# A change to a kernel

A Trainium2 kernel in Tile. Each change is traced through the code before it is run; then its result is given, and at the end why.

## The inputs

From the reference program:

~~~python
D_MODEL = 1024
BATCH = 1
SEQ = 256
DEPTH = 2
CHUNK = 64
HEAD_DIM = 64
ROT_DIM = HEAD_DIM // 4
ROPE_THETA = 500000.0
N_HEADS_A = 6
N_HEADS_B = 5
N_HEADS_C = 5
WIDTH_A = N_HEADS_A * HEAD_DIM
WIDTH_B = N_HEADS_B * HEAD_DIM
WIDTH_C = N_HEADS_C * HEAD_DIM
MIX_WIDTH = WIDTH_A + WIDTH_B + WIDTH_C
IDX_HEADS = 8
IDX_DIM = 64
TOPK_MAX = 256
PREV_CHUNKS = 8
BAND = (PREV_CHUNKS + 1) * CHUNK
REL_CLIP = 128
Q_BLOCK = 128
N_BRANCH = 3
FFN_HIDDEN = -(-8 * D_MODEL // (3 * 256)) * 256
RMS_EPS = 1e-6
FORGET_BIAS_LO = 2.0
FORGET_BIAS_HI = 6.0
SPLIT_SIZES = (WIDTH_A, WIDTH_A, WIDTH_A, IDX_HEADS * IDX_DIM, IDX_DIM, IDX_HEADS,
               3 * WIDTH_B, 3 * WIDTH_C, N_HEADS_C, N_BRANCH * D_MODEL)
IN_WIDTH = sum(SPLIT_SIZES)
kernel_name = 'hybrid_gated_streaming_encoder'
_drawn_inputs = setup_inputs
def setup_inputs(seed: int = 0) -> dict:
    key = jax.random.key(seed)
    ks = jax.random.split(key, 16)
    f32 = jnp.float32
    D = D_MODEL
    nrm = jax.random.normal
    x = nrm(ks[0], (BATCH, SEQ, D), f32)
    c = nrm(ks[1], (BATCH, D), f32)
    offset = jax.random.randint(ks[2], (BATCH, 1), 0, 4096, dtype=jnp.int32)
    positions = offset + jnp.arange(SEQ, dtype=jnp.int32)[None, :]
    ada_w = 0.5 * D ** -0.5 * nrm(ks[3], (DEPTH, D, 6 * D), f32)
    ada_b = 0.01 * nrm(ks[4], (DEPTH, 6 * D), f32)
    norm1_g = 1.0 + 0.05 * nrm(ks[5], (DEPTH, D), f32)
    w_in = D ** -0.5 * nrm(ks[6], (DEPTH, D, IN_WIDTH), f32)
    f_off = sum(SPLIT_SIZES[:8])
    forget_b = jax.random.uniform(ks[7], (DEPTH, N_HEADS_C), f32, FORGET_BIAS_LO, FORGET_BIAS_HI)
    b_in = (0.01 * nrm(ks[8], (DEPTH, IN_WIDTH), f32)).at[:, f_off:f_off + N_HEADS_C].add(forget_b)
    rel_bias = 0.5 * nrm(ks[9], (DEPTH, N_HEADS_B, 2 * REL_CLIP + 1), f32)
    w_branch = WIDTH_B ** -0.5 * nrm(ks[10], (DEPTH, MIX_WIDTH, D), f32)
    w_out = D ** -0.5 * nrm(ks[11], (DEPTH, D, D), f32)
    norm2_g = 1.0 + 0.05 * nrm(ks[12], (DEPTH, D), f32)
    w_ffn_in = D ** -0.5 * nrm(ks[13], (DEPTH, D, 2 * FFN_HIDDEN), f32)
    w_ffn_out = FFN_HIDDEN ** -0.5 * nrm(ks[14], (DEPTH, FFN_HIDDEN, D), f32)
    final_g = 1.0 + 0.05 * nrm(ks[15], (D,), f32)
    return {'x': x, 'c': c, 'positions': positions, 'ada_w': ada_w, 'ada_b': ada_b,
            'norm1_g': norm1_g, 'w_in': w_in, 'b_in': b_in, 'rel_bias': rel_bias,
            'w_branch': w_branch, 'w_out': w_out, 'norm2_g': norm2_g,
            'w_ffn_in': w_ffn_in, 'w_ffn_out': w_ffn_out, 'final_g': final_g}
def setup_inputs(seed=0):
    import zlib
    import numpy as np
    out = dict(_drawn_inputs(seed))
    spreads = {}
    factors = {'ada_b': 3.546, 'norm1_g': 3.352, 'rel_bias': 2.782}
    for name, (base, spread) in spreads.items():
        noise = np.random.default_rng([zlib.crc32(name.encode()), seed]).standard_normal(out[name].shape)
        drawn = base * np.exp(spread * noise) if base else spread * noise
        out[name] = __import__('jax').numpy.asarray(drawn.astype(out[name].dtype))
    for name, factor in factors.items():
        out[name] = (out[name] * factor).astype(out[name].dtype)
    return out
~~~

## The kernel

This version passes the check below. Parts that the changes do not touch are left out, as marked.

~~~python
import math
from contextlib import ExitStack
import numpy as np
import concourse.bass as bass
import concourse.tile as tile
from concourse import mybir
from concourse._compat import with_exitstack
from concourse.masks import make_identity
F32 = mybir.dt.float32
F32R = mybir.dt.float32r
I32 = mybir.dt.int32
AF = mybir.ActivationFunctionType
OP = mybir.AluOpType
PSUM = bass.MemoryType.PSUM
P = 128
D = 1024
S = 256
T = 2
DEPTH = 2
KT = D // P
HD = 64
FFN = 2816
FKT = FFN // P
W_A, W_BC = 384, 320
H_A, H_BC = 6, 5
IN_WIDTH = 6733
EPS = 1e-6
TOPK = 64
ROT, HALF = 16, 8
MASKED = -1e30
NOT_ADMITTED = -3.0e38
TAKEN = -3.3e38
O_QA, O_KA, O_VA, O_QI, O_KI = 0, 384, 768, 1152, 1664
O_B, O_C, O_F, O_G = 1736, 2696, 3656, 3661
def _span(*pairs):
    return np.concatenate([np.arange(o, o + n) for o, n in pairs])
IN_BLOCKS = [
# ... lines 38 to 47 left out
BY_FEATURE = [n for n, _ in IN_BLOCKS if n[0] in "fg"]
BCOL, BROW = {}, {}
# ... lines 50 to 54 left out
N_BCOL = sum(len(c) for m, c in IN_BLOCKS if m in BCOL) // P
N_BROW = sum(len(c) for m, c in IN_BLOCKS if m in BROW)
FFN_BLOCKS = [(o, min(512, FFN - o)) for o in range(0, FFN, 512)]
FFN_OUT_UNITS = [(k0, 4, cb) for k0 in range(0, FKT - 6, 4) for cb in range(2)] + [
    (k0, n, cb) for cb in range(2) for k0, n in ((FKT - 6, 4), (FKT - 2, 2))]
ADA_ORDER = ["sc1", "sh1", "g1", "sc2", "sh2", "g2"]
ADA_COL = {"sh1": 0, "sc1": 1, "g1": 2, "sh2": 3, "sc2": 4, "g2": 5}
BRANCH_ROWS = [(0, W_A), (W_A, W_BC), (W_A + W_BC, W_BC)]
def _in_offsets():
    off, out = 0, []
    for _, cols in IN_BLOCKS:
        out.append(off)
        off += D * len(cols)
    return out, off
IN_OFF, IN_SIZE = _in_offsets()
@with_exitstack
def hybrid_encoder(ctx: ExitStack, tc: tile.TileContext, a):
    nc = tc.nc
    RAW_BUFS, SPLIT_BUFS = 4, 6
    const = ctx.enter_context(tc.tile_pool(name="const", bufs=1))
    mods = ctx.enter_context(tc.tile_pool(name="mods", bufs=2))
    rows = ctx.enter_context(tc.tile_pool(name="rows", bufs=1))
    rawp = ctx.enter_context(tc.tile_pool(name="rawp", bufs=RAW_BUFS))
    splitp = ctx.enter_context(tc.tile_pool(name="splitp", bufs=SPLIT_BUFS))
    work = ctx.enter_context(tc.tile_pool(name="work", bufs=2))
    small = ctx.enter_context(tc.tile_pool(name="small", bufs=4))
    psum = ctx.enter_context(tc.tile_pool(name="psum", bufs=1, space=PSUM))
    def ps_gemm(w):
        return psum.tile([P, 512], F32, tag="g", name="ps_g", bufs=4)[:, :w]
    def ps_x():
        return psum.tile([P, 512], F32, tag="x", name="ps_x", bufs=4)
    def flat(src, off, dims):
        return bass.AP(tensor=src.tensor, offset=src.offset + off, ap=dims)
    plan = []
    st_load, st_item, st_piece = [0], [0], [0]
    raws, ready = {}, []
    pieces_out, pieces_done = [0], [0]
    def emit_load(i):
        it = plan[i]
        if it[0] == "w":
            _, src, off, nk, w = it
        else:
            _, l, name, q = it
            src, nk, w = a["ada_w"], 4, 512
            off = ((l * 6 + ADA_ORDER.index(name)) * 4 + q) * P * 2048
        raw = rawp.tile([P, 4 * 512], F32, tag="raw", name="raw")
        nc.sync.dma_start(raw[:, :nk * w], flat(src, off, [[nk * w, P], [1, nk * w]]))
        raws[i] = raw
    raw_free = [0]
    def more_loads():
        while st_load[0] < len(plan) and st_load[0] < raw_free[0] + RAW_BUFS:
            emit_load(st_load[0])
            st_load[0] += 1
    def pump(limit=99):
        more_loads()
        while limit > 0 and st_item[0] < st_load[0] and pieces_out[0] - pieces_done[0] < SPLIT_BUFS:
            i = st_item[0]
            it = plan[i]
            limit -= 1
            if it[0] == "w":
                _, src, off, nk, w = it
                k = st_piece[0]
                n = min(2, nk - k)
                hi = splitp.tile([P, 2 * 512], F32R, tag="whi", name="whi")[:, :n * w]
                lo = splitp.tile([P, 2 * 512], F32R, tag="wlo", name="wlo")[:, :n * w]
                r = raws[i][:, k * w:(k + n) * w]
                nc.scalar.activation(hi, r, AF.Copy)
                nc.vector.tensor_sub(lo, r, hi.bitcast(F32))
                ready.append((hi.rearrange("p (k w) -> p k w", w=w), lo.rearrange("p (k w) -> p k w", w=w), n))
                pieces_out[0] += 1
                st_piece[0] = k + n
                if st_piece[0] < nk:
                    continue
                st_piece[0] = 0
                raw_free[0] += 1
            else:
                spawn(ada_mac(*it[1:], raws[i]))
            del raws[i]
            st_item[0] += 1
            more_loads()
    def get():
        while not ready:
            pump(1)
            if not ready:
                advance(urgent)
        return ready.pop(0)
    def done(n=1, more=True):
        pieces_done[0] += n
        if more:
            pump()
    WINDOW = 3
    clock = [0.0]
    queue, active, urgent = [], [], []
    def advance(gens):
        for e in list(gens):
            if clock[0] >= e[1]:
                try:
                    e[1] = clock[0] + next(e[0])
                except StopIteration:
                    gens.remove(e)
    def beat(ns):
        clock[0] += ns
        advance(urgent)
        while len(active) < WINDOW and queue and not (queue[0] is None and active):
            g = queue.pop(0)
            if g is not None:
                active.append([g, clock[0]])
        advance(active)
    def spawn(g, first=0.0):
        urgent.append([g, clock[0] + first])
    def drain(flag=None):
        while (queue or active or urgent) if flag is None else not flag():
            beat(1000.0)
    posi = const.tile([P, T], I32, name="posi")
    nc.scalar.dma_start(posi, a["posT"])
    cond = const.tile([P, D], F32, name="cond")
    nc.scalar.dma_start(cond, flat(a["c"], 0, [[0, P], [1, D]]))
    x_sb = []
    for t in range(T):
        xt = const.tile([P, D], F32, name=f"x{t}")
# ... lines 175 to 177 left out
    ident = const.tile([P, P], F32, name="ident")
    make_identity(nc, ident)
    adab = const.tile([P, DEPTH, 6, KT], F32, name="adab")
    nc.gpsimd.dma_start(adab, a["ada_bT"])
    ngain = const.tile([P, DEPTH, 2, KT], F32, name="ngain")
    nc.gpsimd.dma_start(ngain, a["norm_gT"])
    bcol = const.tile([P, DEPTH, N_BCOL], F32, name="bcol")
    nc.gpsimd.dma_start(bcol, a["b_col"])
    ones = const.tile([P, P], F32, name="ones")
    nc.vector.memset(ones, 1.0)
    neghalf = const.tile([P, 1], F32, name="neghalf")
    nc.vector.memset(neghalf, -0.5)
    tri = const.tile([P, P], F32, name="tri")
    causal = const.tile([P, 384], F32, name="causal")
    halfpi = const.tile([P, 1], F32, name="halfpi")
    cc = const.tile([P, T, ROT], F32, name="cc")
    sn = const.tile([P, T, HALF], F32, name="sn")
    nsn = const.tile([P, T, HALF], F32, name="nsn")
    def more_constants():
        nc.gpsimd.affine_select(out=tri, in_=ones, compare_op=OP.is_ge, fill=0.0, base=0,
                                pattern=[[1, P]], channel_multiplier=-1)
        nc.vector.memset(causal, 0.0)
        for o in (0, 256):
            nc.gpsimd.affine_select(out=causal[:, o:o + P], in_=causal[:, o:o + P], compare_op=OP.is_ge,
                                    fill=-MASKED, base=0, pattern=[[-1, P]], channel_multiplier=1)
    def rope_tables():
        nc.vector.memset(halfpi, math.pi / 2)
        inv = small.tile([P, HALF], F32, name="inv", bufs=1)
# ... lines 206 to 208 left out
        posf = small.tile([P, T], F32, name="posf", bufs=1)
        nc.vector.tensor_copy(posf, posi)
        r = small.tile([P, T, HALF], F32, name="ang", bufs=1)
# ... lines 212 to 214 left out
        k = small.tile([P, T, HALF], F32, name="kk", bufs=1)
        kh = small.tile([P, T, HALF], F32, name="kh", bufs=1)
# ... lines 217 to 233 left out
        nc.vector.tensor_scalar(nsn, sn, -1.0, None, op0=OP.mult)
    def mm3(ps, lh, ll, wh, wl, start, stop):
        nc.tensor.matmul(ps, lh, wh, start=start, stop=False)
        nc.tensor.matmul(ps, lh, wl, start=False, stop=False)
        nc.tensor.matmul(ps, ll, wh, start=False, stop=stop)
    hT = [const.tile([P, T, KT, P], F32R, name=f"hT{i}") for i in range(2)]
    def evac_split(ps, hi, lo):
        nc.scalar.activation(hi, ps, AF.Copy)
        nc.vector.tensor_sub(lo, ps, hi.bitcast(F32))
    mod, q_done = {}, [0]
    def ada_mac(l, name, q, r):
        if q == 0:
            mod[l, name] = mods.tile([P, KT], F32, tag="m" + name, name="m" + name)
# ... lines 247 to 262 left out
        if name[0] == "g" and q % 2:
            yield 3000
            if q == 1:
                mod[l, name + "row"] = rows.tile([P, D], F32, tag="grow", name="grow")
# ... lines 267 to 271 left out
    class Norm:
        def __init__(self, t, l=None, which=None):
            self.t, self.l, self.which = t, l, which
            self.sq = small.tile([P, 2], F32, name="sq")
            self.xn = work.tile([P, D], F32, tag="xn", name="xn")
        def square(self, cb):
            cs = slice(cb * 512, (cb + 1) * 512)
            nc.scalar.activation(self.xn[:, cs], x_sb[self.t][:, cs], AF.Square, accum_out=self.sq[:, cb:cb + 1])
        def rstd(self):
            v = small.tile([P, 1], F32, name="var")
            nc.gpsimd.tensor_tensor(v, self.sq[:, 0:1], self.sq[:, 1:2], op=OP.add)
            nc.gpsimd.tensor_scalar(v, v, 1.0 / D, EPS, op0=OP.mult, op1=OP.add)
            self.rs = small.tile([P, 1], F32, name="rs")
            nc.gpsimd.tensor_tensor(self.rs, v, neghalf, op=OP.pow)
        def scale(self, on_act=False):
            if on_act:
                nc.scalar.activation(self.xn, x_sb[self.t], AF.Copy, scale=self.rs)
            else:
                nc.vector.tensor_scalar(self.xn, x_sb[self.t], self.rs, None, op0=OP.mult)
        def transpose(self, g):
            ps = ps_x()
            for j in range(4):
                kt = g * 4 + j
                nc.tensor.transpose(ps[:, j * P:(j + 1) * P], self.xn[:, kt * P:(kt + 1) * P], ident)
            return ps
        def modulate(self, g, ps, on_act, h=None, part=(0, 4)):
            sc, sh = mod[self.l, f"sc{self.which}"], mod[self.l, f"sh{self.which}"]
            if h is None:
                h = work.tile([P, 512], F32, tag="h32", name="h32")
            for j in range(*part):
                kt = g * 4 + j
                js = slice(j * P, (j + 1) * P)
                if on_act:
                    nc.scalar.activation(h[:, js], ps[:, js], AF.Identity, bias=sh[:, kt:kt + 1],
                                         scale=sc[:, kt:kt + 1])
                else:
                    nc.vector.tensor_scalar(h[:, js], ps[:, js], sc[:, kt:kt + 1], sh[:, kt:kt + 1],
                                            op0=OP.mult, op1=OP.add)
            return h
        def split(self, g, h, part=(0, 4)):
            hi, lo = [v[:, self.t, g * 4 + part[0]:g * 4 + part[1], :].rearrange("p k q -> p (k q)") for v in hT]
            h = h[:, part[0] * P:part[1] * P]
            nc.scalar.activation(hi, h, AF.Copy)
            nc.vector.tensor_sub(lo, h, hi.bitcast(F32))
        def to_hT(self):
            ps = [self.transpose(g) for g in range(2)]
            h = [self.modulate(g, ps[g], g == 0) for g in range(2)]
            for g in range(2):
                self.split(g, h[g])
    def piece_mm(ps, t, kt0, pc, last, act=hT, beats=True):
        wh, wl, n = pc
        for k in range(n):
            kt = kt0 + k
            for tt in ((0, 1) if t is None else (t,)):
                mm3(ps[tt], act[0][:, tt, kt, :], act[1][:, tt, kt, :], wh[:, k], wl[:, k],
                    start=(kt == 0), stop=(kt == last))
            if beats:
                beat((3 if t is not None else 6) * wh.shape[2] * 0.42)
    def block(w):
        ps = [ps_gemm(w) for _ in range(T)]
        for p in range(4):
            piece_mm(ps, None, 2 * p, get(), KT - 1)
            done()
        return ps
    def mm3_T(ps, f, wh, wl, ah, al, start, stop):
        c = slice(f * P, (f + 1) * P)
        first = start and f % 2 == 0
        nc.tensor.matmul(ps, wh[:, c], ah, start=first, stop=False, skip_group_check=True)
        nc.tensor.matmul(ps, wh[:, c], al, start=False, stop=False, skip_group_check=True)
        nc.tensor.matmul(ps, wl[:, c], ah, start=False, stop=stop, skip_group_check=True)
    def block_T(w):
        ps = [ps_gemm(512) for _ in range(w // 256)]
        for p in range(4):
            wh, wl, n = get()
            for f in range(w // P):
                for k in range(n):
                    kt = 2 * p + k
                    mm3_T(ps[f // 2][:, (f % 2) * S:(f % 2 + 1) * S], f, wh[:, k], wl[:, k],
                          hT[0][:, :, kt, :], hT[1][:, :, kt, :], kt == 0, kt == KT - 1)
                beat(6 * 107)
            done()
        return ps
    def residual(l, name, t, cb, ps):
        g = mod[l, name + "row"][:, cb * 512:(cb + 1) * 512]
        xs = x_sb[t][:, cb * 512:(cb + 1) * 512]
        tmp = work.tile([P, 512], F32, tag="h32", name="tmp")
        nc.vector.tensor_mul(tmp, ps, g)
        nc.vector.tensor_add(xs, xs, tmp)
    def closing(l, name, pso, pcs, k0, last, act, norms, first_w):
        def run(t, cb):
            kt = k0
            for pc in pcs[cb]:
                piece_mm({t: pso[t, cb]}, t, kt, pc, last, act)
                kt += pc[2]
        run(0, 0)
        residual(l, name, 0, 0, pso[0, 0])
        norms[0].square(0)
        run(0, 1)
        residual(l, name, 0, 1, pso[0, 1])
        norms[0].square(1)
        norms[0].rstd()
        if first_w is None:
            norms[0].finish()
        else:
            norms[0].scale()
        run(1, 0)
        done(len(pcs[0]), False)
        residual(l, name, 1, 0, pso[1, 0])
        norms[1].square(0)
        if first_w is None:
            run(1, 1)
            residual(l, name, 1, 1, pso[1, 1])
            norms[1].square(1)
            norms[1].rstd()
            norms[1].finish()
            return None
        norms[0].to_hT()
        pump()
        run(1, 1)
        residual(l, name, 1, 1, pso[1, 1])
        norms[1].square(1)
        norms[1].rstd()
        norms[1].scale()
        done(len(pcs[1]), False)
        ps = [ps_gemm(first_w) for _ in range(T)]
        held = []
        for p in range(4):
            held.append(get())
            piece_mm(ps, 0, 2 * p, held[p], KT - 1, beats=False)
            if p == 2:
                norms[1].to_hT()
                pump()
        for p in range(4):
            piece_mm(ps, 1, 2 * p, held[p], KT - 1)
            done()
        return ps
    def mixer(l, ap, first):
        st = {}
        y = [work.tile([P, D], F32, tag="xn", name=f"y{i}") for i in range(2)]
        def bias_row(name, w):
            if name in BY_FEATURE:
                return None
            b = work.tile([P, 512], F32, tag="brow", name="bias")[:, :w]
            nc.gpsimd.dma_start(b, flat(a["b_row"], l * N_BROW + BROW[name], [[0, P], [1, w]]))
            return b
        def rope(view, t):
            H = view.shape[1]
            xr = view[:, :, 0:ROT]
            ta = ap.tile([P, 8, ROT], F32, tag="ra", name="ra")[:, :H]
            tb = ap.tile([P, 8, ROT], F32, tag="rb", name="rb")[:, :H]
            def bc(v):
                return v[:, None, :].to_broadcast([P, H, v.shape[1]])
            nc.gpsimd.tensor_tensor(ta, xr, bc(cc[:, t]), op=OP.mult)
            nc.gpsimd.tensor_tensor(tb[:, :, :HALF], xr[:, :, HALF:], bc(nsn[:, t]), op=OP.mult)
            nc.gpsimd.tensor_tensor(tb[:, :, HALF:], xr[:, :, :HALF], bc(sn[:, t]), op=OP.mult)
            nc.gpsimd.tensor_tensor(xr, ta, tb, op=OP.add)
        def to_pairs(src, width, dst, scale):
            n = -(-width // P)
            for p0 in range(0, n, 2):
# ... lines 431 to 446 left out
        def biased(ps, w, b):
            out = []
            for t in range(T):
                pr = ap.tile([P, 512], F32, tag="pr", name="pr", bufs=4)
                nc.vector.tensor_add(pr[:, :w], ps[t], b)
                out.append(pr)
            return out
        def heads(v, H):
            return v.rearrange("p (h d) -> p h d", d=HD)
        def evac(name, w, ps, b):
            if name == "qi":
# ... lines 458 to 461 left out
                st["qi"] = ap.tile([P, 5, S], F32, tag="qiW", name="qiT", bufs=1)[:, :4]
                yield from to_pairs(pr, 512, st["qi"], 1.0)
            elif name == "kwv":
                kk = []
                st["wi"] = ap.tile([P, T, 8], F32, name="wi", bufs=1)
                st["va"] = ap.tile([P, T, W_A], F32, name="va", bufs=1)
                for t in range(T):
                    pr = ap.tile([P, P], F32, tag="k2", name="k2")
# ... lines 470 to 478 left out
                st["ki"] = ap.tile([P, 1, S], F32, name="kiT", bufs=1)
                yield from to_pairs(kk, P, st["ki"], 1.0)
            elif name in ("qa", "ka"):
# ... lines 482 to 485 left out
                dst = ap.tile([P, 3, S], F32, name=name[0] + "aT", bufs=1)
                yield from to_pairs(pr, w, dst, 0.125 if name[0] == "q" else 1.0)
                st[name] = dst
            elif name in ("vb", "vf"):
                v = ap.tile([P, T, w], F32, name="v_" + name, bufs=1)
# ... lines 491 to 493 left out
            elif name[0] == "f":
                n = len(ps)
                dst = [ap.tile([P, 3 - n, S] if n == 1 else [P, 2, S], F32, name=f"{name}_{i}", bufs=1) for i in range(n)]
# ... lines 497 to 505 left out
            else:
                g = []
                for i in range(2):
                    gt = ap.tile([P, 512], F32, tag="gate", name="gate", bufs=4)
# ... lines 510 to 517 left out
        def scores(q, k):
            ps = ps_x()
            nc.tensor.matmul(ps[:, 0:P], q[:, 0:P], k[:, 0:P], start=True, stop=True)
            nc.tensor.matmul(ps[:, P:3 * P], q[:, P:S], k, start=True, stop=True)
            return ps
        def operands(br, h):
            r = slice((h % 2) * HD, (h % 2) * HD + HD)
            if br > 0 and h == 4:
                r = slice((br - 1) * HD, br * HD)
                return st["q4"][r], st["k4"][r]
            return st["q" + "abc"[br]][r, h // 2, :], st["k" + "abc"[br]][r, h // 2, :]
        REG = [slice(0, P), slice(P, 3 * P)]
        def idx_head(h):
            if h == 0:
                st["sc"] = ap.tile([P, 384], F32, name="sc", bufs=1)
# ... lines 533 to 535 left out
            re = ap.tile([P, 384], F32, tag="lg", name="re", bufs=WINDOW)
# ... lines 537 to 545 left out
        def topk(t):
# ... lines 547 to 552 left out
            for i in range(TOPK // 8):
                m8 = small.tile([P, 8], F32, name="m8")
# ... lines 555 to 561 left out
        def load_rel():
            st["rel"] = ap.tile([P, H_BC, S], F32, tag="qiW", name="relW", bufs=1)
            nc.gpsimd.dma_start(st["rel"], flat(a["relW"], l * P * H_BC * S, [[H_BC * S, P], [1, H_BC * S]]))
            nc.gpsimd.memset(st["rel"][0:HD, :, 192:256], MASKED)
            yield 0
        def forget():
            f = ap.tile([P, T, H_BC], F32, name="fl", bufs=1)
            nc.vector.tensor_copy(f, st["vf"][:, :, W_BC:W_BC + H_BC])
            ab = ap.tile([P, T, H_BC], F32, name="fa", bufs=1)
# ... lines 571 to 580 left out
            F = ap.tile([P, T, H_BC], F32, name="F", bufs=1)
# ... lines 582 to 584 left out
        def forget_bias(h, b):
            F = st["F"]
            ps = ps_x()
            for t in range(T):
                nc.tensor.transpose(ps[:, t * P:(t + 1) * P], F[:, t, h:h + 1].to_broadcast([P, P]), ident)
            nc.vector.scalar_tensor_tensor(b[:, REG[0]], ps[:, 0:P], F[:, 0, h:h + 1], causal[:, REG[0]],
                                           op0=OP.subtract, op1=OP.add)
            nc.vector.scalar_tensor_tensor(b[:, REG[1]], ps[:, 0:S], F[:, 1, h:h + 1], causal[:, REG[1]],
                                           op0=OP.subtract, op1=OP.add)
        def head(br, h):
# ... lines 595 to 600 left out
            if h == 0:
                st["o", br] = ap.tile([P, T, W_A], F32, tag="o", name="o")
            o = st["o", br]
            lg = ap.tile([P, 384], F32, tag="lg", name="lg", bufs=WINDOW)
# ... lines 605 to 608 left out
            mx = small.tile([P, T], F32, name="mx")
            sm = small.tile([P, T], F32, name="sm")
# ... lines 611 to 632 left out
        def finish(br):
            yield 2500
            while br > 0 and ("done", br - 1) not in st:
                yield 0
            o = st["o", br]
            width = W_A if br == 0 else W_BC
            oh = ap.tile([P, 3, S], F32R, tag="oh", name="oh", bufs=1)
            ol = ap.tile([P, 3, S], F32R, tag="ol", name="ol", bufs=1)
            for c in range(3):
                w = min(P, width - c * P)
                ps = ps_x()
                for t in range(T):
                    nc.tensor.transpose(ps[:w, t * P:(t + 1) * P], o[:, t, c * P:c * P + w], ident)
                evac_split(ps[:w, :S], oh[:w, c], ol[:w, c])
                yield 500
            st["oT", br] = (oh, ol)
        def split_y(cb, i):
            f0 = cb * 4 + 2 * i
            yv = y[cb][:, i * 512:(i + 1) * 512].rearrange("p (f t q) -> p t f q", f=2, t=T)
            hi, lo = [v[:, :, f0:f0 + 2, :] for v in hT]
            nc.scalar.activation(hi, yv, AF.Copy)
            nc.vector.tensor_sub(lo, yv, hi.bitcast(F32))
        def branch(br, cb):
            oh, ol = st["oT", br]
            width = W_A if br == 0 else W_BC
            g = st[f"g{br * 2 + cb}"]
            ps = [ps_gemm(512) for _ in range(2)]
            pcs = [get(), get()]
            for f in range(4):
                for c in range(3):
                    wh, wl, _ = pcs[c // 2]
                    w = min(P, width - c * P)
                    mm3_T(ps[f // 2][:, (f % 2) * S:(f % 2 + 1) * S], f, wh[:w, c % 2], wl[:w, c % 2],
                          oh[:w, c], ol[:w, c], c == 0, c == 2)
                if f % 2:
                    i = f // 2
                    yi = y[cb][:, i * 512:(i + 1) * 512]
                    if br == 0:
                        nc.vector.scalar_tensor_tensor(yi, g[i], 1.0, ps[i], op0=OP.add, op1=OP.mult)
                    else:
                        nc.vector.scalar_tensor_tensor(g[i], g[i], 1.0, ps[i], op0=OP.add, op1=OP.mult)
                        nc.vector.tensor_add(yi, yi, g[i])
                    if (br, cb) == (2, 1):
                        split_y(1, i)
                beat(9 * 107)
            done(2)
        at = {
            "kwv": [None] + [(idx_head, h) for h in range(8)] + [None, (topk, 0), (topk, 1)],
            "ka": [None, (load_rel,)] + [(head, 0, h) for h in range(6)] + [None, (finish, 0)],
            "vb": [None] + [(head, 1, h) for h in range(5)] + [None, (finish, 1)],
            "vf": [None, (forget,), None] + [(head, 2, h) for h in range(5)] + [None, (finish, 2)],
        }
        bias = {0: bias_row(IN_BLOCKS[0][0], len(IN_BLOCKS[0][1]))}
        def later(f, args):
            if f is finish:
                spawn(finish(*args))
                return
            yield from f(*args)
        for i, (name, cols) in enumerate(IN_BLOCKS):
            w = len(cols)
            if name == "g5":
                drain(lambda: ("oT", 2) in st and "g4" in st)
                branch(2, 0)
            if i + 1 < len(IN_BLOCKS):
# ... lines 697 to 702 left out
            d = next(e, None)
            if d is not None:
                spawn(e, d)
            if name == "g5":
                for j in range(2):
                    split_y(0, j)
            if name in at:
                queue.append(wait_for([u[0] for u in urgent]))
                queue.extend(None if q is None else later(q[0], q[1:]) for q in at[name])
            if name in ("g1", "g3"):
                br = int(name[1]) // 2
                drain(lambda: ("oT", br) in st and f"g{br * 2 + 1}" in st)
                branch(br, 0)
                branch(br, 1)
                st["done", br] = True
        drain(lambda: "g5" in st)
        branch(2, 1)
        drain()
        pso = {}
        pcs = {0: [], 1: []}
        for kg in range(2):
            for cb in range(2):
                for p in range(2):
                    pc = get()
                    if kg == 1:
                        pcs[cb].append(pc)
                        continue
                    if p == 0:
                        pso[0, cb], pso[1, cb] = ps_gemm(512), ps_gemm(512)
                    piece_mm({t: pso[t, cb] for t in range(T)}, None, 2 * p, pc, KT - 1)
                    done()
        drain()
        norms = [Norm(t, l, 2) for t in range(T)]
        return closing(l, "g1", pso, pcs, 4, KT - 1, hT, norms, FFN_BLOCKS[0][1])
    def wait_for(gens):
        while any(g is u[0] for g in gens for u in urgent):
            yield 0
    def ffn(l, fp, first, next_w, norms_of):
        aT = [fp.tile([P, FKT, S], F32R, name=f"aT{i}", bufs=1) for i in range(2)]
        aV = [v.rearrange("p k (t q) -> p t k q", t=T) for v in aT]
        def act(k0, n, sg):
            yield 4000
            for t in range(T):
                pt = ps_x()
                for j in range(n):
                    nc.tensor.transpose(pt[:, j * P:(j + 1) * P], sg[t][:, j * P:(j + 1) * P], ident)
                evac_split(pt[:, :n * P].rearrange("p (k q) -> p k q", q=P), aV[0][:, t, k0:k0 + n],
                           aV[1][:, t, k0:k0 + n])
                yield 1000
        def silu(ps):
            out = []
            for p in ps:
                g = fp.tile([P, 512], F32, tag="sg", name="sg", bufs=4)
                nc.scalar.activation(g, p, AF.Silu)
                out.append(g)
            return out
        for c0, w in FFN_BLOCKS:
            k0 = c0 // P
            if first:
                sg = silu(first.pop(0))
                psu = block(w)
                for t in range(T):
                    nc.vector.tensor_mul(sg[t], sg[t], psu[t])
                e = act(k0, w // P, sg)
                spawn(e, next(e))
                continue
            sg = silu(block_T(w))
            psu = block_T(w)
            for i, g in enumerate(sg):
                nc.vector.tensor_mul(g, g, psu[i])
                hi, lo = [v[:, k0 + 2 * i:k0 + 2 * i + 2, :].rearrange("p k q -> p (k q)") for v in aT]
                nc.scalar.activation(hi, g, AF.Copy)
                nc.vector.tensor_sub(lo, g, hi.bitcast(F32))
        pso = {}
        pcs = {0: [], 1: []}
        for k0, nk, cb in FFN_OUT_UNITS:
            for p in range(0, nk, 2):
                pc = get()
                if k0 >= FKT - 6:
                    pcs[cb].append(pc)
                    continue
                if k0 == 0 and p == 0:
                    pso[0, cb], pso[1, cb] = ps_gemm(512), ps_gemm(512)
                piece_mm({t: pso[t, cb] for t in range(T)}, None, k0 + p, pc, FKT - 1, aV)
                done()
        drain()
        return closing(l, "g2", pso, pcs, FKT - 6, FKT - 1, aV, norms_of(), next_w)
    def ada_items(l, names):
        return [("ada", l, n, q) for n in names for q in range(4)]
    def mix(ws, adas, skip):
        out, n = [], len(ws)
        todo = list(adas)
        for i, w in enumerate(ws):
            out.append(w)
            want = len(adas) * (i + 1 - skip) // max(1, n - 2 * skip)
            while todo and len(adas) - len(todo) < want:
                out.append(todo.pop(0))
        return out + todo
    def in_unit(l, i, kg):
        w = len(IN_BLOCKS[i][1])
        return ("w", a["w_in"], l * IN_SIZE + IN_OFF[i] + kg * P * 4 * w, 4, w)
    def mixer_units(l):
        ws = []
        for i, (name, _) in enumerate(IN_BLOCKS):
            ws += [in_unit(l, i, kg) for kg in range(2)]
            brs = {"g1": [(0, 0), (0, 1)], "g3": [(1, 0), (1, 1)], "g4": [(2, 0)], "g5": [(2, 1)]}.get(name, [])
            ws += [("w", a["w_branch"], ((l * 3 + br) * 2 + cb) * P * 1536, 3, 512) for br, cb in brs]
        ws += [("w", a["w_out"], (l * 4 + cb * 2 + kg) * P * 2048, 4, 512) for kg in range(2) for cb in range(2)]
        return ws
    def ffn_units(l):
        ws, off = [], l * 2 * D * FFN
        for _, w in FFN_BLOCKS:
            for _ in range(2):
                ws += [("w", a["w_ffn_in"], off + kg * P * 4 * w, 4, w) for kg in range(2)]
                off += D * w
        off = l * FFN * D
        for k0, nk, cb in FFN_OUT_UNITS:
            ws.append(("w", a["w_ffn_out"], off + k0 * P * D + cb * nk * P * 512, nk, 512))
        return ws
    ws = mixer_units(0)
    ada = [[("ada", 0, n, q) for n in ("sc1", "sh1")] for q in range(4)]
    plan += ada[0] + [ws[0]] + ada[1] + [ws[2]] + ada[2] + [ws[1]] + ada[3] + [ws[3]]
    plan += mix(ws[4:], ada_items(0, ["g1", "sc2", "sh2"]), 4)
    plan += mix(ffn_units(0), ada_items(0, ["g2"]) + ada_items(1, ["sc1", "sh1"]), 4)
    plan += mix(mixer_units(1), ada_items(1, ["g1", "sc2", "sh2"]), 4)
    plan += mix(ffn_units(1), ada_items(1, ["g2"]), 4)
    class Final(Norm):
        def finish(self):
            for cb in range(2):
                cs = slice(cb * 512, (cb + 1) * 512)
                nc.vector.scalar_tensor_tensor(self.xn[:, cs], x_sb[self.t][:, cs], self.rs, gain[:, cs],
                                               op0=OP.mult, op1=OP.mult)
                nc.sync.dma_start(a["out"][self.t * P:(self.t + 1) * P, cs], self.xn[:, cs])
        def scale(self):
            pass
    nc.vector.tensor_scalar(bcol[:, :, BCOL["g0"]:], bcol[:, :, BCOL["g0"]:], 0.5, None, op0=OP.mult)
# ... lines 839 to 843 left out
    rope_tables()
    norms = [Norm(t, 0, 1) for t in range(T)]
    xps = {}
    for t in range(T):
        for cb in range(2):
            norms[t].square(cb)
        norms[t].rstd()
        norms[t].scale(on_act=True)
# ... lines 852 to 854 left out
    first = [[ps_gemm(len(IN_BLOCKS[i][1])) for _ in range(T)] for i in range(2)]
    hs, held = {}, [[], []]
    for q in range(4):
        g, two = q // 2, ((q % 2) * 2, (q % 2) * 2 + 2)
        while (0, f"sh1") not in mod or q_done[0] <= q:
            pump(1)
            advance(urgent)
        for t in range(T):
            if q % 2 == 0:
                hs[t] = None
            hs[t] = norms[t].modulate(g, xps[t, g], t == 0, hs[t], two)
        for t in range(T):
            norms[t].split(g, hs[t], two)
        if q % 2 == 0:
            for i in range(2):
                held[i] = [get(), get()]
        for i in range(2):
            piece_mm(first[i], None, 2 * q, held[i][q % 2], KT - 1, beats=q == 3)
        if q % 2:
            done(4, q == 3)
    for l in range(DEPTH):
        with tc.tile_pool(name=f"mix{l}", bufs=2) as ap:
            ps = mixer(l, ap, first)
        first = [ps]
        last = l + 1 == DEPTH
        with tc.tile_pool(name=f"ffn{l}", bufs=2) as fp:
            if last:
                gain = fp.tile([P, D], F32, name="gain", bufs=1)
                nc.gpsimd.dma_start(gain, flat(a["final_g"], 0, [[0, P], [1, D]]))
                ffn(l, fp, first, None, lambda: [Final(t) for t in range(T)])
            else:
                ps = ffn(l, fp, first, len(IN_BLOCKS[0][1]), lambda: [Norm(t, l + 1, 1) for t in range(T)])
                first = [ps]
def _blocks(w, cols):
    out = []
    for c0, n in cols:
        b = w[:, c0:c0 + n].reshape(-1, P, n)
        for k0 in range(0, b.shape[0], 4):
            out.append(b[k0:k0 + 4].transpose(1, 0, 2).ravel())
    return np.concatenate(out)
def _layout(i):
    i = {k: np.asarray(v) for k, v in i.items()}
    a = {}
    a["x"] = np.ascontiguousarray(i["x"].reshape(S, D))
# ... lines 899 to 928 left out
        for k0 in range(0, FFN, 512):
# ... lines 930 to 933 left out
def kernel(**inputs):
    import concourse.bacc as bacc
    from concourse.bass_utils import run_bass_kernel_spmd
    arrays = _layout(inputs)
    nc = bacc.Bacc("TRN2", target_bir_lowering=False, num_devices=1)
    aps = {k: nc.dram_tensor(f"in_{k}_dram", v.shape, mybir.dt.from_np(v.dtype), kind="ExternalInput").ap()
           for k, v in arrays.items()}
    aps["out"] = nc.dram_tensor("out_0_dram", (S, D), F32, kind="ExternalOutput").ap()
    with tile.TileContext(nc) as tc:
        hybrid_encoder(tc, aps)
    r = run_bass_kernel_spmd(nc, [{f"in_{k}_dram": v for k, v in arrays.items()}], core_ids=[0])
    return r.results[0]["out_0_dram"].reshape(1, S, D)
~~~

## The check

Each version is built for the chip and then run in the instruction-level simulator with its race detector on. The run must end, and the outputs must be finite and agree with the reference within bounds. A version can fail by a data race, a semaphore race, a deadlock, NaN or inf, wrong values, a read of memory that it has not written, or a refusal by the build. The simulator fills memory that was never written with NaN and refuses most reads of bytes that still belong to an earlier tile. Tile gives a tile its slot at its first write; tiles of one tag take their slots in the order in which the code first writes them, while other ready work may be reordered; a deadlock over slots is found when the kernel is built.

## Change 1, to the kernel above

~~~diff
--- before.py
+++ after.py
@@ -1,5 +1,5 @@
 import math
-from contextlib import ExitStack
+from contextlib import ExitStack, contextmanager
 import numpy as np
 import concourse.bass as bass
 import concourse.tile as tile
@@ -71,6 +71,7 @@
 def hybrid_encoder(ctx: ExitStack, tc: tile.TileContext, a):
     nc = tc.nc
     RAW_BUFS, SPLIT_BUFS = 4, 6
+    OUT_HELD, OUT_EXTRA, FFN_HELD, FFN_EXTRA = 6, 8, 6, 3
     const = ctx.enter_context(tc.tile_pool(name="const", bufs=1))
     mods = ctx.enter_context(tc.tile_pool(name="mods", bufs=2))
     rows = ctx.enter_context(tc.tile_pool(name="rows", bufs=1))
@@ -88,7 +89,12 @@
     plan = []
     st_load, st_item, st_piece = [0], [0], [0]
     raws, ready = {}, []
-    pieces_out, pieces_done = [0], [0]
+    piece_pools, piece_out = [(splitp, SPLIT_BUFS), None], [0, 0]
+    def free_pool():
+        for i, e in enumerate(piece_pools):
+            if e is not None and piece_out[i] < e[1]:
+                return i
+        return None
     def emit_load(i):
         it = plan[i]
         if it[0] == "w":
@@ -107,7 +113,7 @@
             st_load[0] += 1
     def pump(limit=99):
         more_loads()
-        while limit > 0 and st_item[0] < st_load[0] and pieces_out[0] - pieces_done[0] < SPLIT_BUFS:
+        while limit > 0 and st_item[0] < st_load[0] and free_pool() is not None:
             i = st_item[0]
             it = plan[i]
             limit -= 1
@@ -115,13 +121,15 @@
                 _, src, off, nk, w = it
                 k = st_piece[0]
                 n = min(2, nk - k)
-                hi = splitp.tile([P, 2 * 512], F32R, tag="whi", name="whi")[:, :n * w]
-                lo = splitp.tile([P, 2 * 512], F32R, tag="wlo", name="wlo")[:, :n * w]
+                pi = free_pool()
+                pool, bufs = piece_pools[pi]
+                hi = pool.tile([P, 2 * 512], F32R, tag="whi", name="whi", bufs=bufs)[:, :n * w]
+                lo = pool.tile([P, 2 * 512], F32R, tag="wlo", name="wlo", bufs=bufs)[:, :n * w]
                 r = raws[i][:, k * w:(k + n) * w]
                 nc.scalar.activation(hi, r, AF.Copy)
                 nc.vector.tensor_sub(lo, r, hi.bitcast(F32))
-                ready.append((hi.rearrange("p (k w) -> p k w", w=w), lo.rearrange("p (k w) -> p k w", w=w), n))
-                pieces_out[0] += 1
+                ready.append((hi.rearrange("p (k w) -> p k w", w=w), lo.rearrange("p (k w) -> p k w", w=w), n, pi))
+                piece_out[pi] += 1
                 st_piece[0] = k + n
                 if st_piece[0] < nk:
                     continue
@@ -138,8 +146,9 @@
             if not ready:
                 advance(urgent)
         return ready.pop(0)
-    def done(n=1, more=True):
-        pieces_done[0] += n
+    def done(*pcs, more=True):
+        for pc in pcs:
+            piece_out[pc[3]] -= 1
         if more:
             pump()
     WINDOW = 3
@@ -319,7 +328,7 @@
             for g in range(2):
                 self.split(g, h[g])
     def piece_mm(ps, t, kt0, pc, last, act=hT, beats=True):
-        wh, wl, n = pc
+        wh, wl, n, _ = pc
         for k in range(n):
             kt = kt0 + k
             for tt in ((0, 1) if t is None else (t,)):
@@ -330,8 +339,9 @@
     def block(w):
         ps = [ps_gemm(w) for _ in range(T)]
         for p in range(4):
-            piece_mm(ps, None, 2 * p, get(), KT - 1)
-            done()
+            pc = get()
+            piece_mm(ps, None, 2 * p, pc, KT - 1)
+            done(pc)
         return ps
     def mm3_T(ps, f, wh, wl, ah, al, start, stop):
         c = slice(f * P, (f + 1) * P)
@@ -342,14 +352,15 @@
     def block_T(w):
         ps = [ps_gemm(512) for _ in range(w // 256)]
         for p in range(4):
-            wh, wl, n = get()
+            pc = get()
+            wh, wl, n, _ = pc
             for f in range(w // P):
                 for k in range(n):
                     kt = 2 * p + k
                     mm3_T(ps[f // 2][:, (f % 2) * S:(f % 2 + 1) * S], f, wh[:, k], wl[:, k],
                           hT[0][:, :, kt, :], hT[1][:, :, kt, :], kt == 0, kt == KT - 1)
                 beat(6 * 107)
-            done()
+            done(pc)
         return ps
     def residual(l, name, t, cb, ps):
         g = mod[l, name + "row"][:, cb * 512:(cb + 1) * 512]
@@ -357,54 +368,40 @@
         tmp = work.tile([P, 512], F32, tag="h32", name="tmp")
         nc.vector.tensor_mul(tmp, ps, g)
         nc.vector.tensor_add(xs, xs, tmp)
-    def closing(l, name, pso, pcs, k0, last, act, norms, first_w):
-        def run(t, cb):
-            kt = k0
-            for pc in pcs[cb]:
+    def closing(l, name, pso, items, last, act, norms, next_w):
+        def run(t, part):
+            for cb, kt, pc in part:
                 piece_mm({t: pso[t, cb]}, t, kt, pc, last, act)
-                kt += pc[2]
-        run(0, 0)
-        residual(l, name, 0, 0, pso[0, 0])
-        norms[0].square(0)
-        run(0, 1)
-        residual(l, name, 0, 1, pso[0, 1])
-        norms[0].square(1)
+                if t == 1:
+                    done(pc, more=False)
+                if kt + pc[2] - 1 == last:
+                    residual(l, name, t, cb, pso[t, cb])
+                    norms[t].square(cb)
+        run(0, items)
         norms[0].rstd()
-        if first_w is None:
-            norms[0].finish()
-        else:
-            norms[0].scale()
-        run(1, 0)
-        done(len(pcs[0]), False)
-        residual(l, name, 1, 0, pso[1, 0])
-        norms[1].square(0)
-        if first_w is None:
-            run(1, 1)
-            residual(l, name, 1, 1, pso[1, 1])
-            norms[1].square(1)
-            norms[1].rstd()
-            norms[1].finish()
-            return None
+        norms[0].scale()
+        half = len(items) // 2
+        run(1, items[:half])
         norms[0].to_hT()
-        pump()
-        run(1, 1)
-        residual(l, name, 1, 1, pso[1, 1])
-        norms[1].square(1)
+        run(1, items[half:])
         norms[1].rstd()
         norms[1].scale()
-        done(len(pcs[1]), False)
-        ps = [ps_gemm(first_w) for _ in range(T)]
+        if next_w is None:
+            norms[1].to_hT()
+            return None
+        ps = {(t, b): ps_gemm(w) for t in range(T) for b, w in enumerate(next_w)}
         held = []
-        for p in range(4):
-            held.append(get())
-            piece_mm(ps, 0, 2 * p, held[p], KT - 1, beats=False)
-            if p == 2:
+        for b in range(len(next_w)):
+            for p in range(4):
+                pc = get()
+                held.append((b, 2 * p, pc))
+                piece_mm({0: ps[0, b]}, 0, 2 * p, pc, KT - 1, beats=False)
+            if b == 0:
                 norms[1].to_hT()
-                pump()
-        for p in range(4):
-            piece_mm(ps, 1, 2 * p, held[p], KT - 1)
-            done()
-        return ps
+        for b, kt, pc in held:
+            piece_mm({1: ps[1, b]}, 1, kt, pc, KT - 1)
+            done(pc)
+        return [[ps[t, b] for t in range(T)] for b in range(len(next_w))]
     def mixer(l, ap, first):
         st = {}
         y = [work.tile([P, D], F32, tag="xn", name=f"y{i}") for i in range(2)]
@@ -660,7 +657,7 @@
             pcs = [get(), get()]
             for f in range(4):
                 for c in range(3):
-                    wh, wl, _ = pcs[c // 2]
+                    wh, wl = pcs[c // 2][:2]
                     w = min(P, width - c * P)
                     mm3_T(ps[f // 2][:, (f % 2) * S:(f % 2 + 1) * S], f, wh[:w, c % 2], wl[:w, c % 2],
                           oh[:w, c], ol[:w, c], c == 0, c == 2)
@@ -675,7 +672,7 @@
                     if (br, cb) == (2, 1):
                         split_y(1, i)
                 beat(9 * 107)
-            done(2)
+            done(*pcs)
         at = {
             "kwv": [None] + [(idx_head, h) for h in range(8)] + [None, (topk, 0), (topk, 1)],
             "ka": [None, (load_rel,)] + [(head, 0, h) for h in range(6)] + [None, (finish, 0)],
@@ -718,26 +715,22 @@
         drain(lambda: "g5" in st)
         branch(2, 1)
         drain()
-        pso = {}
-        pcs = {0: [], 1: []}
-        for kg in range(2):
-            for cb in range(2):
-                for p in range(2):
-                    pc = get()
-                    if kg == 1:
-                        pcs[cb].append(pc)
-                        continue
-                    if p == 0:
-                        pso[0, cb], pso[1, cb] = ps_gemm(512), ps_gemm(512)
-                    piece_mm({t: pso[t, cb] for t in range(T)}, None, 2 * p, pc, KT - 1)
-                    done()
+    def out_proj(l):
+        pso = {(t, cb): ps_gemm(512) for t in range(T) for cb in range(2)}
+        items = [(cb, kg * 4 + 2 * p) for kg in range(2) for cb in range(2) for p in range(2)]
+        open_items(pso, items[:-OUT_HELD], KT - 1, hT)
+        items = [(cb, kt, get()) for cb, kt in items[-OUT_HELD:]]
         drain()
-        norms = [Norm(t, l, 2) for t in range(T)]
-        return closing(l, "g1", pso, pcs, 4, KT - 1, hT, norms, FFN_BLOCKS[0][1])
+        return closing(l, "g1", pso, items, KT - 1, hT, [Norm(t, l, 2) for t in range(T)], [FFN_BLOCKS[0][1]] * 2)
+    def open_items(pso, items, last, act):
+        for cb, kt in items:
+            pc = get()
+            piece_mm({t: pso[t, cb] for t in range(T)}, None, kt, pc, last, act)
+            done(pc)
     def wait_for(gens):
         while any(g is u[0] for g in gens for u in urgent):
             yield 0
-    def ffn(l, fp, first, next_w, norms_of):
+    def ffn_in(l, fp, sp, first):
         aT = [fp.tile([P, FKT, S], F32R, name=f"aT{i}", bufs=1) for i in range(2)]
         aV = [v.rearrange("p k (t q) -> p t k q", t=T) for v in aT]
         def act(k0, n, sg):
@@ -752,7 +745,7 @@
         def silu(ps):
             out = []
             for p in ps:
-                g = fp.tile([P, 512], F32, tag="sg", name="sg", bufs=4)
+                g = sp.tile([P, 512], F32, tag="sg", name="sg", bufs=4)
                 nc.scalar.activation(g, p, AF.Silu)
                 out.append(g)
             return out
@@ -760,7 +753,7 @@
             k0 = c0 // P
             if first:
                 sg = silu(first.pop(0))
-                psu = block(w)
+                psu = first.pop(0)
                 for t in range(T):
                     nc.vector.tensor_mul(sg[t], sg[t], psu[t])
                 e = act(k0, w // P, sg)
@@ -773,20 +766,14 @@
                 hi, lo = [v[:, k0 + 2 * i:k0 + 2 * i + 2, :].rearrange("p k q -> p (k q)") for v in aT]
                 nc.scalar.activation(hi, g, AF.Copy)
                 nc.vector.tensor_sub(lo, g, hi.bitcast(F32))
-        pso = {}
-        pcs = {0: [], 1: []}
-        for k0, nk, cb in FFN_OUT_UNITS:
-            for p in range(0, nk, 2):
-                pc = get()
-                if k0 >= FKT - 6:
-                    pcs[cb].append(pc)
-                    continue
-                if k0 == 0 and p == 0:
-                    pso[0, cb], pso[1, cb] = ps_gemm(512), ps_gemm(512)
-                piece_mm({t: pso[t, cb] for t in range(T)}, None, k0 + p, pc, FKT - 1, aV)
-                done()
         drain()
-        return closing(l, "g2", pso, pcs, FKT - 6, FKT - 1, aV, norms_of(), next_w)
+        return aV
+    def ffn_out(l, aV, next_w, norms):
+        pso = {(t, cb): ps_gemm(512) for t in range(T) for cb in range(2)}
+        items = [(cb, k0 + p) for k0, nk, cb in FFN_OUT_UNITS for p in range(0, nk, 2)]
+        open_items(pso, items[:-FFN_HELD], FKT - 1, aV)
+        items = [(cb, kt, get()) for cb, kt in items[-FFN_HELD:]]
+        return closing(l, "g2", pso, items, FKT - 1, aV, norms, next_w)
     def ada_items(l, names):
         return [("ada", l, n, q) for n in names for q in range(4)]
     def mix(ws, adas, skip):
@@ -827,7 +814,7 @@
     plan += mix(mixer_units(1), ada_items(1, ["g1", "sc2", "sh2"]), 4)
     plan += mix(ffn_units(1), ada_items(1, ["g2"]), 4)
     class Final(Norm):
-        def finish(self):
+        def to_hT(self):
             for cb in range(2):
                 cs = slice(cb * 512, (cb + 1) * 512)
                 nc.vector.scalar_tensor_tensor(self.xn[:, cs], x_sb[self.t][:, cs], self.rs, gain[:, cs],
@@ -871,20 +858,31 @@
         for i in range(2):
             piece_mm(first[i], None, 2 * q, held[i][q % 2], KT - 1, beats=q == 3)
         if q % 2:
-            done(4, q == 3)
+            done(*held[0], *held[1], more=q == 3)
+    @contextmanager
+    def more_pieces(name, bufs):
+        with tc.tile_pool(name=name, bufs=bufs) as pool:
+            piece_pools[1] = (pool, bufs)
+            yield
+            piece_pools[1] = None
+            piece_out[1] = 0
     for l in range(DEPTH):
+        last = l + 1 == DEPTH
         with tc.tile_pool(name=f"mix{l}", bufs=2) as ap:
-            ps = mixer(l, ap, first)
-        first = [ps]
-        last = l + 1 == DEPTH
+            mixer(l, ap, first)
+        with more_pieces(f"mid{l}", OUT_EXTRA):
+            first = out_proj(l)
         with tc.tile_pool(name=f"ffn{l}", bufs=2) as fp:
+            with tc.tile_pool(name=f"silu{l}", bufs=4) as sp:
+                aV = ffn_in(l, fp, sp, first)
             if last:
                 gain = fp.tile([P, D], F32, name="gain", bufs=1)
                 nc.gpsimd.dma_start(gain, flat(a["final_g"], 0, [[0, P], [1, D]]))
-                ffn(l, fp, first, None, lambda: [Final(t) for t in range(T)])
-            else:
-                ps = ffn(l, fp, first, len(IN_BLOCKS[0][1]), lambda: [Norm(t, l + 1, 1) for t in range(T)])
-                first = [ps]
+            with more_pieces(f"end{l}", FFN_EXTRA):
+                if last:
+                    ffn_out(l, aV, None, [Final(t) for t in range(T)])
+                else:
+                    first = ffn_out(l, aV, [len(c) for _, c in IN_BLOCKS[:2]], [Norm(t, l + 1, 1) for t in range(T)])
 def _blocks(w, cols):
     out = []
     for c0, n in cols:
~~~

### Trace

1. The hunks in diff order:
- The import adds `contextmanager`, and the constants are `OUT_HELD=6, OUT_EXTRA=8, FFN_HELD=6, FFN_EXTRA=3`.
- `pieces_out/pieces_done` become `piece_pools` and `piece_out`, with `free_pool` choosing index 0 (`splitp`, 6) and then index 1.
- `pump` takes `whi`/`wlo` from the chosen pool and records `pi` in the piece. `done(*pcs)` lowers `piece_out[pc[3]]`.
- `piece_mm` and `block_T` unpack four fields, `block` passes `pc` on, and `branch` takes `pcs[c // 2][:2]`.
- `closing` holds pieces in `items` and opens four `g` banks for two following blocks.
- `out_proj`, `open_items`, `ffn_in` and `ffn_out` replace the old tails, and `sg` moves to pool `silu{l}`.
- `Final.finish` becomes `Final.to_hT`.
- `more_pieces` opens a temporary pool as index 1 and clears it on exit. The layer loop nests the pools.

2. Tuple shapes. Pieces are now `(hi, lo, n, pi)`. `wh, wl, n, _ = pc` and `pcs[c // 2][:2]` match, `pc[2]` in `closing` is `n`, and `done(*held[0], *held[1], more=q == 3)` passes four pieces. Nothing unpacks three fields any more.

3. Item order in `out_proj`. `items` runs kg 0 (cb 0, kt 0,2; cb 1, kt 0,2), then kg 1 (cb 0, kt 4,6; cb 1, kt 4,6). The plan lists `w_out` units by kg and then cb, so the order agrees. The open part is (0,0),(0,2). The six held are (1,0),(1,2),(0,4),(0,6),(1,4),(1,6). `kt + pc[2] - 1 == last` gives 6+2-1 = 7, so each residual fires once per cb. For cb 1, kt 0 starts inside `closing` with `start=(kt == 0)`, before anything else enters that bank.

4. Item order in `ffn_out`. The last four units are (16,4,0),(20,2,0),(16,4,1),(20,2,1), which is six pieces and equals `FFN_HELD`. The ending test is 20+2-1 = 21 = `FKT-1`. All `kt=0` pieces lie in the open part. This order closes too.

5. PSUM. `closing` opens four `g` banks while `pso` holds four. Each residual reads `pso[t, cb]` before the new banks are written in program order, so every old bank has all its readers first. The next layer's `first` is now two blocks, and the mixer's entry already took two blocks for layer 0.

6. Pieces on entry to `mid0`. Call the `w_out` pieces w0..w7 and the FFN pieces f0, f1, and so on. With `splitp` filled to six, w0..w5 sit in it. `done(w0)` pumps: w6 goes to `splitp`, and w7 and f0..f6 go to the `mid0` pool, making 8. `done(w1)` pumps f7 into `splitp`. The total is 14, with w2..w7 held and f0..f7 ready.

7. Can `run(0, items)` stall on slots? All six held pieces already have slots, and `run(1, ...)` uses `more=False`. The counts afterwards are `piece_out[0] = 1` (f7) and `piece_out[1] = 7` (f0..f6). The eight `get()` calls take f0..f7 from `ready`. No wait arises there.

8. The last loop is `for b, kt, pc in held: ... done(pc)`, with `more=True`. What does `done(f0)` pump? `piece_out` becomes [1, 6]. `free_pool` returns 0 five times, so f8..f12 enter `splitp`; then it returns 1. FFN units 4, 5, 6 carry f8..f13, since `want = 12*(i+1-4)//28` is 0 for i = 4 and 5, and 1 only at i = 6. So f13 is written into `mid0` before any ada item. An ada item only spawns work and does not stop the loop. Loads refill through `more_loads`; the raw release inside `ada_mac` is left out, but f13 comes before it.

9. Middle and last trips: `done(f1)` through `done(f6)` each free one `mid0` slot, and `pump` can refill it with a later piece. `done(f7)` frees a `splitp` slot. At the end `ready` holds f8 onward, up to 14 pieces. At least f13 lives in `mid0`, and up to eight may.

10. Pool exit. After `yield`, `more_pieces` runs `piece_pools[1] = None` and `piece_out[1] = 0`, and the pool closes. Does anything drop or consume `ready` first? `closing` returns immediately and `out_proj` returns its result. No line does, so f13 stays in `ready` with a tile from a closed pool.

11. Who reads f13? `ffn_in` consumes `first` for block 0, then `silu(block_T(w))` takes f8..f11, and the second `block_T` takes f12..f15. Those matmuls read the `mid0` bytes. Meanwhile `ffn0` and `silu0` open over the same space. `mid0` spans 8*(4096+4096) = 65536 bytes. `aT0`/`aT1` take 2*22528 = 45056 bytes, and `sg` takes four slots of 2048 from about 45056 to 53248. Both fall inside the `mid0` range, with `sg` over its `wlo` part.

12. What follows from that overlap? A tile's release depends on all its accessors, so the new tiles over `mid0` must wait for the matmuls on f13 and its neighbours. The first `sg` write is the `Silu` of `first[0]`. All four `g` banks are held by `first`, and they become free only when `sg` has been written and multiplied with `psu`. The `block_T` matmuls on f8..f15 need `g` banks. So `sg` waits for the f13 matmuls, those wait for `g` banks, and the banks wait for `sg`. The cycle closes with no way out. If instead closure gave the bytes away without regard to later reads, the f13 matmuls would read bytes now belonging to `aT` or `sg`.

13. The count also goes wrong. `done(f13)` in `ffn_in` takes `piece_out[1]` from 0 to -1 and on down, so at `end0` `free_pool` admits more than `FFN_EXTRA = 3` pieces into three slots, while `run(0, items)` needs all six held pieces before `t == 1` releases them. That comes later than step 12.

14. `Final.to_hT` is called for norm 0 after `rstd`, and for norm 1 through `next_w is None`. `gain` is written before `ffn_out`. Both are sound.

15. Weighing. Pieces left in a closed pool are certain by the counts in step 8, already in layer 0. The forecast is a slot deadlock found at the build, since the new pools' tiles wait for readers that need banks those tiles must free. The rival is a read of bytes owned by another tile, should closing a pool ignore later readers.

Verdict before the run: it deadlocks (chance of passing: 8 in 100).

### Result

The version deadlocked.

~~~text
DeadlockException: Deadlock detected!
Tile bias_5177 (needed by I-5178, InstDMACopy from kernel.py::412) is waiting for a slot of tag 'brow' of pool 'work' (bufs=2); all of that tag's slots are held by bias_5157, bias_5159.
Tile ps_g_3304 (needed by I-3306, InstMatmult from kernel.py::349) is waiting for a slot of tag 'g' of pool 'psum' (bufs=4); all of that tag's slots are held by ps_g_3084, ps_g_3085, ps_g_3086, ps_g_3087.
Tile whi_3337 (needed by I-3339, InstActivation from kernel.py::129) is waiting for a slot of tag 'whi' (without tag= or offset=, a tile's tag is its name) of pool 'splitp' (bufs=6); all of that tag's slots are held by whi_3166, whi_3170, whi_3176, whi_3180, whi_3186, whi_3283.
Tile raw_3446 (needed by I-3447, InstDMACopy from kernel.py::107) is waiting for a slot of tag 'raw' (without tag= or offset=, a tile's tag is its name) of pool 'rawp' (bufs=4); all of that tag's slots are held by raw_3258, raw_3265, raw_3287, raw_3381.
If the tiles on a line above must be live at the same time, raise bufs= for their tag or give some of them another tag.
  line 940, in kernel: with tile.TileContext(nc) as tc:
~~~

## Trying a fix

Step 12 found this cycle. `ps_g_3304` is the first `block_T` bank; `ps_g_3084` to `ps_g_3087` are the four banks in `first`, whose `sg` waits on later pieces left in closed `mid0`. The `whi`, `raw` and `brow` lines are likely consequences. Refilling must end before the last `done` loop.

~~~diff
--- before.py
+++ after.py
@@ -399,4 +399,5 @@
             if b == 0:
                 norms[1].to_hT()
+        piece_pools[1] = None
         for b, kt, pc in held:
             piece_mm({1: ps[1, b]}, 1, kt, pc, KT - 1)
~~~

In `mid0`, w7 and f0 to f6 are consumed inside `closing`; later refills go only to `splitp`. At `end0`, 6 + 3 slots cover the eight next pieces, and `get` pumps one at a time, so none is left over. `piece_out[1]` also ends at 0, which cures step 13. No space is added. The remaining risk is a second fault in layer 1's mixer entry with two blocks, or in left-out lines. Chance of passing: 86 in 100.

The patched version passed the check.

The run confirms that the patched version builds and passes, though not on a chip. It does not show on which tile `sg` waited. The patch cures the fault. The cause's "Refilling must end" is too wide: `splitp` is still refilled in the last loop. Given up are refills of the temporary pool's freed slots there. `piece_out[1] = 0` could become an assertion, since a reset hides any leftover piece.

## Why change 1 failed

The rule comes from the code: a piece placed in a temporary pool must be consumed before that pool closes, unless its reader depends on nothing that waits for the tiles of a later pool on the closed pool's bytes. Here the reader did, through the `g` banks. Before the change, every piece lived in `splitp`, which stays open for the whole kernel. A piece could then be made well ahead of its block without holding bytes that a later pool needs.

On a chip. The build stops while the instructions are being ordered, so no program exists and nothing reaches a chip.

The trace in hindsight. Steps 8, 10 and 12 decided it. Recounted: w2 to w7 held and f0 to f7 ready make 14; `want` first reaches 1 at i = 6; 65536, 45056 and 53248 bytes all hold. One detail of step 12 is too strong: only the two `g` banks that hold `psu` wait for the multiply, while the two that `Silu` reads are free once `sg` is written. The ring does not need that detail.

The result speaks against step 12's alternative: the build stopped with a deadlock, and no read of bytes that belong to another tile was reported. That `sg` waits on the bytes of f13 or of another surplus piece stays likely, since it rests on how pools reuse space, and the message names no `sg` line.

Step 13's negative count did arise while the failing version's code was traced, since the message already names a tile of layer 1's mixer, which comes after `end0`. No line of the message shows its effect. In the patched version the temporary pool's pieces are all consumed inside `open_items` or `closing`, so the count is already 0 when `more_pieces` resets it.

To carry over. When a prefetcher may fill a temporary pool, count the pieces placed in that pool before it closes against those of them got inside it. Any surplus piece in the temporary pool is read later and can hold the space that the next pool needs.
